# A change to a kernel

A Trainium2 kernel in raw Bass. Each change is traced through the code before it is run; then its result is given, and at the end why.

## The inputs

From the reference program:

~~~python
D_MODEL = 1024
BATCH = 1
SEQ = 1024
DEPTH = 2
DEC_BATCH = 8
DEC_SEQ = 4
PAST_LEN = 4096
PAGE_SIZE = 128
N_MIXERS = 2
HEAD_DIM = 64
A_HEADS = 12
A_KV_HEADS = 4
A_GROUP = A_HEADS // A_KV_HEADS
WINDOW = 128
BLOCK = 128
W_BUF = min(WINDOW, PAST_LEN)
B_WIDTH = 768
B_GROUPS = 4
B_GROUP_DIM = B_WIDTH // B_GROUPS
CHUNK = 128
X_HEADS = 4
X_WIDTH = X_HEADS * HEAD_DIM
N_MEM = 256
D_FF = 2816
CONV_W = 3
N_A = (DEPTH + 1) // 2
N_B = DEPTH // 2
A_Q = A_HEADS * HEAD_DIM
A_KV = A_KV_HEADS * HEAD_DIM
A_IN = A_Q + 2 * A_KV + X_WIDTH
A_OUT = A_Q + X_WIDTH
B_IN = 2 * B_WIDTH + X_WIDTH
B_OUT = B_WIDTH + X_WIDTH
EPS = 1e-6
NEG = -1e30
kernel_name = 'swa_sink_gmlp_chunk_memattn_convffn_step'
~~~

The reference program's inputs, by name, type and shape:

~~~text
x_prompt: float32 [1, 1024, 1024]
x_sample: float32 [8, 4, 1024]
cache_win_k: float32 [1, 8, 128, 4, 64]
cache_win_v: float32 [1, 8, 128, 4, 64]
cache_mem_k: float32 [2, 8, 256, 4, 64]
cache_mem_v: float32 [2, 8, 256, 4, 64]
state_conv: float32 [2, 8, 2, 2816]
mem_prompt: float32 [1, 256, 1024]
norm1_g: float32 [2, 1024]
norm2_g: float32 [2, 1024]
mem_norm_g: float32 [2, 1024]
w_in_a: float32 [1, 1024, 1536]
q_norm_a: float32 [1, 64]
k_norm_a: float32 [1, 64]
sinks_a: float32 [1, 12]
w_out_a: float32 [1, 1024, 1024]
w_in_b: float32 [1, 1024, 1792]
v_norm_b: float32 [1, 768]
w_s_b: float32 [1, 4, 128, 128]
b_s_b: float32 [1, 4, 128]
w_out_b: float32 [1, 1024, 1024]
w_mem_kv: float32 [2, 1024, 512]
xq_norm: float32 [2, 64]
xk_norm: float32 [2, 64]
w_ffn_in: float32 [2, 1024, 5632]
conv_w: float32 [2, 3, 2816]
conv_b: float32 [2, 2816]
w_down: float32 [2, 2816, 1024]
~~~

## The kernel

This version passes the check below. Parts that the changes do not touch are left out, as marked.

~~~python
from contextlib import ExitStack
import concourse.bass as bass
from concourse import mybir
F32 = mybir.dt.float32
F32R = mybir.dt.float32r
ACT = mybir.ActivationFunctionType
ALU = mybir.AluOpType
AX = mybir.AxisListType.X
P = 128
D_MODEL = 1024
KD = D_MODEL // P
SEQ = 1024
# ... lines 13 to 44 left out
ALL_ROW = 20
NSEL = 11
N_SSQ = (KD - 1) * NCH
RING = 4
KEYS_S = BLOCK + TS
def unit_tiles(layer):
    return [8, 9, *range(8), 10, 11] if layer == 0 else [12, 13, *range(6, 12), *range(6)]
def stat_tiles(layer):
    return unit_tiles(layer)[0:10 if layer == 0 else 8]
NORM_ORDER = [*range(24, 30), *range(24)]
STAT_AT = {(3, 0): [0], (3, 1): [1], (3, 2): [2], (4, 1): [3], (5, 1): [4], (6, 1): [5], (7, 1): [6], (8, 1): [7],
           (11, 0): [8, 9]}
MEM_AT = {(6, 2): 2, (7, 0): 5, (7, 2): 3, (8, 0): 6}
SETS_AT = {9: [(0, 4), (1, 0), (1, 4), (2, 0), (2, 4), (3, 0)], 10: [(0, 4), (1, 0), (1, 4), (2, 0), (2, 4), (3, 0)],
           11: [(2, 4), (3, 0)]}
def set_at(u, c, k):
    at = SETS_AT.get(u, [])
    return 6 * (u - 9) + at.index((c, k)) if (c, k) in at else None
def piece(e):
    return e // KD, e % KD
FRONT = [("in", 0), ("in", 1)]
for _u in range(2, IN_A):
    FRONT.append(("in", _u))
    if _u < 6:
        FRONT += [("mem", 2 * (_u - 2)), ("mem", 2 * (_u - 2) + 1)]
X_LANDS = [0, 2, 4, 8, 16]
FRONT_RB = [6, 7, 5]
NORM_BANK = [6, 7, 5]
MEANS_AFTER = [1, 2, 9]
def mean_bank(u, c):
    return 6 + c if c < 2 else 3 * ((u + 1) % 2) + 2
FRONT_X = [(0, 0), (1, 0), (0, 1), (1, 1), (0, 2), (1, 2)]
def item_pairs(layer):
    out = [("mem", p, 2 * b) for p in range(2) for b in range(NB // 2)]
    if layer == 0:
        out += [("swa", q, 2 * b) for q in range(6) for b in range(NB // 2)]
    return out
def item(layer, n):
    kind, q, b = item_pairs(layer)[n // 2]
    return kind, q, b + n % 2
def down_bank(q, last):
    return (3 + (q + 1) % 5) if not last else [0, 1, 2, 6, 7][q] if q < 5 else 3 + q % 5
SAMPLE_AT = (5, 0)
PE_STEPS = ({0: "window scores", 1: "memory scores", 3: "window turn", 4: "new turn", 5: "memory turn",
             6: "window values", 7: "memory values", 8: "first outputs", 9: "last outputs"},
            {0: "memory scores", 3: "memory turn", 4: "memory values", 5: "last outputs"})
ACT_STEPS = ({1: "window exp", 2: "memory exp", 3: "window turn", 4: "new turn", 5: "memory turn",
              6: "window values", 7: "memory values"},
             {1: "memory exp", 3: "memory turn", 4: "memory values"})
DVE_STEPS = ({0: "window top", 1: "memory top", 2: "window sums", 3: "memory sums", 8: "first outputs",
              9: "last outputs"},
             {0: "memory top", 2: "memory sums", 5: "last outputs"})
# ... lines 97 to 102 stand in the diff
    return (8 if layer == 0 else 12) + p
def out_tile(layer, k):
    return k if k < 6 else mem_tile(layer, k - 6)
def hybrid_step(nc, d, o, slopes):
    ctx = ExitStack()
    with ctx:
        cursor = [(nc.sbuf_base + 31) // 32 * 32]
        def size(shape):
            n = 4
            for s in shape[1:]:
                n *= s
            return (n + 31) // 32 * 32
        def put(name, shape, dt=F32):
            t = nc.alloc_sbuf_tensor_at(name, shape, dt, offset=cursor[0])
            cursor[0] += size(shape)
            return t
        def sem(name):
            return ctx.enter_context(nc.semaphore(name))
        x = put("x", [P, KD, T])
        raw = put("raw", [P, 2, D_MODEL])
        w_hi = put("w_hi", [P, 2, D_MODEL], F32R)
        w_lo = put("w_lo", [P, 2, D_MODEL], F32R)
        ident = put("ident", [P, P])
        sel = put("sel", [P, NSEL, 32])
        gain = put("gain", [P, 6, KD])
        hgain = put("hgain", [P, 6])
        qgain = put("qgain", [P, 3])
        vgain = put("vgain", [P, 6])
        cols = put("cols", [P, 8])
        sink_p = put("sink_p", [P, 12])
        sink_s = put("sink_s", [P, 3])
        nsink_p = put("nsink_p", [P, 12])
        nsink_s = put("nsink_s", [P, 3])
        conv_c = put("conv_c", [P, 2, NF, 4])
        state_at = cursor[0]
        state_in = put("state_in", [P, NF, 16])
        state_out_at = cursor[0]
        state_out = put("state_out", [P, NF, 18])
        state_end = cursor[0]
        cursor[0] = state_at
        halves_a = put("halves_a", [P, P])
        ones_a = put("ones_a", [P, P])
        assert cursor[0] <= state_out_at
        cursor[0] = state_end
        mem_k = put("mem_k", [P, 4, N_MEM])
        mem_v = put("mem_v", [P, 2, 2, 256])
        h_at = cursor[0]
        h_hi = put("h_hi", [P, KD, T], F32R)
        h_lo = put("h_lo", [P, KD, T], F32R)
        r_at = cursor[0]
        cursor[0] = h_at
        s_k = put("s_k", [P, 2, DEC_BATCH, KEYS_S])
# ... lines 155 to 214 left out
        p_t = put("p_t", [P, 2, 2 * 2 * P])
# ... lines 216 to 228 left out
        p_t1 = put("p_t1", [P, 2, 2 * 2 * P])
# ... lines 230 to 259 left out
        assert stat_at >= rb_at and hole_end <= rstd_at - size([96, CH])
        rb = put("rb", [P, T])
        assert mix_at + size([P, 2, T]) <= rb_at and gate_at + size([P, 2, T]) <= rb_at
        assert end_a <= top and end_b <= top, (end_a, end_b, top)
        ps = ctx.enter_context(nc.psum_tensor("ps", [P, 8, 512], F32))
        def banks(b, n, width):
            return ps[:, b:b + n, :].rearrange("p b n -> p (b n)")[:, 0:width]
        consts = sem("consts_landed")
        consts2 = sem("sel_t_landed")
        gain_landed = sem("gain_landed")
        x_landed = [sem(f"x_landed{j}") for j in range(len(X_LANDS))]
        mem_landed = sem("mem_landed")
        state_landed = sem("state_landed")
        raw_landed = [sem(f"raw_landed{s}") for s in range(2)]
        hi_cut = sem("hi_cut")
        prepped = sem("units_prepared")
        proj = sem("chunks_projected")
        freed = [sem(f"chunks_taken{s}") for s in range(2)]
        squared = sem("squares_written")
        squared_x = sem("x_squares_written")
        added_x = sem("x_squares_added")
        first_landed, first_hi, first_lo = sem("first_half_landed"), sem("first_half_high"), sem("first_half_low")
        first_scaled = sem("first_units_scaled")
        ssq_added = sem("squares_added")
        ssq_sum = sem("square_sums")
        rooted = sem("roots_written")
        recip = sem("rstd_written")
        ones_made = sem("ones_made")
        sel_cut, z_hi = sem("sel_t_rounded"), sem("z_rstd_high_part")
        spread = sem("rstd_spread")
        rb_taken = sem("rstd_of_tokens_written")
        h_cut = sem("h_high_parts")
        h_ready = sem("h_low_parts")
        outs = sem("outputs_written")
        state_stored = sem("conv_state_written")
        neg = sem("constants_derived")
        v_stored = sem("window_v_stored")
        n_out = [0]
        mem_sqd, mem_add, mem_st, mem_root, mem_rs = (sem(f"mem_{n}") for n in
            ("squared", "squares_added", "stat", "root", "rstd"))
        mem_hc, mem_hr = (sem(f"mem_h_{n}") for n in ("high", "ready"))
        mem_rbt, mem_stored = sem("mem_rstd_of_tokens_written"), sem("mem_v_stored")
        mem_kn, mem_vt = sem("mem_k_normed"), sem("mem_v_turned")
        mem_vd = sem("mem_v_taken")
        mem_ksq = sem("mem_k_squared")
        mem_proj, mem_taken = sem("mem_projected"), sem("mem_projections_taken")
        mx = []
        gate_names = ("gate_in", "masked", "gate_turned", "gate_taken", "gate_mixed", "gate_biased", "gate_mult",
                      "gelud", "z_sq_added")
        local_names = ("z_spread", "turned", "turned_taken", "s_keys", "bias_made", "sink_put", "s_biased")
        for l in range(2):
            names = ("z_sq", "z_stat", "z_root", "z_rstd", "z_spread", "z_normed", "turned", "turned_taken",
# ... lines 312 to 318 stand in the diff
        a_pre, c0_done, conv1, conv_done, silued, c_scaled, g_cut, g_done = (
            [sem(f"{n}{l}") for l in range(2)] for n in
            ("prefix_copied", "conv_started", "conv_tap1", "conv_done", "silu_done", "silu_scaled", "g_high",
             "g_ready"))
        dn_done, dn_added = sem("down_projected"), sem("down_added")
        zeroed = sem("conv_padding_zeroed")
        st_copied = sem("conv_state_copied")
        CONST_LOADS = [("ident", ident), ("sel", sel), ("hgain", hgain), ("vgain", vgain),
                       ("cols", cols), ("sink_p", sink_p), ("sink_s", sink_s), ("conv_c", conv_c),
                       ("nd_p", nd_p), ("nd_s", nd_s)]
        NCONST = len(CONST_LOADS)
        block = ctx.enter_context(nc.Block())
        @block.sync
        def _(sp):
            def load_front(n):
                kind, q = FRONT[n]
                sp.dma_start(raw[:, n % 2], d["w"][S_INA + unit_tiles(0)[q] if kind == "in" else q]).then_inc(raw_landed[n % 2], 16)
            def load_x(j, ks, c):
                cs = slice(c * CH, (c + 1) * CH)
                sp.dma_start(x[:, ks, cs], d["x_t"][:, ks, cs]).then_inc(x_landed[j], 16)
            first = d["w"][S_INA + unit_tiles(0)[0]]
            sp.dma_start(raw[:, 0, 0:D_MODEL // 2], first[:, 0:D_MODEL // 2]).then_inc(first_landed, 16)
            load_x(0, slice(0, 2), 0)
            sp.dma_start(gain[:, :, :], d["gain"]).then_inc(gain_landed, 16)
            sp.dma_start(raw[:, 0, D_MODEL // 2:], first[:, D_MODEL // 2:]).then_inc(raw_landed[0], 16)
            load_x(1, slice(2, 4), 0)
            load_x(2, slice(4, KD), 0)
            load_front(1)
            load_x(3, slice(0, KD), 1)
            load_x(4, slice(0, KD), 2)
            for name, t in CONST_LOADS:
                sp.dma_start(t[:], d[name]).then_inc(consts, 16)
            sp.dma_start(mem_x[:, :, :], d["mem_t"]).then_inc(mem_landed, 16)
            sp.dma_start(sel_t[:, :, :], d["sel_t"]).then_inc(consts2, 16)
            for n in range(2, len(FRONT)):
                sp.wait_ge(prepped, n - 1)
                load_front(n)
            def stream(i0, i1):
                with sp.Fori(i0, i1) as i:
                    for s in range(2):
                        sp.wait_ge(prepped, 2 * i + s - 1)
                        sp.dma_start(raw[:, s:s + 1], d["w"][bass.ds(2 * i + s, 1)].rearrange("o p n -> p o n")) \
                          .then_inc(raw_landed[s], 16)
            stream(S_OUTA // 2, (S_OUTA + 2) // 2)
            m = mx[0]
            sp.wait_ge(proj, 3 * (R_INA + IN_A))
            for i in range(2):
                sp.dma_start(s_k[:, i, :, 0:BLOCK], d["s_k"][:, i]).then_inc(m["caches"], 16)
            sp.dma_start(s_mk[0][:, :, :, :], d["s_mk"][0]).then_inc(m["caches"], 16)
            sp.wait_ge(freed[0], 3 * ((R_INA + IN_A) // 2))
            sp.wait_ge(freed[1], 3 * ((R_INA + IN_A) // 2))
            sp.dma_start(o["win_v_p"], z[:, 10:12, T - BLOCK:T]).then_inc(v_stored, 16)
# ... lines 371 to 388 left out
        def _(pool):
# ... lines 390 to 443 left out
            for l in range(2):
# ... lines 445 to 455 left out
                def normalise(n):
# ... lines 457 to 462 left out
                    ins.then_inc(m["normed"], 1)
# ... lines 464 to 491 left out
                if l == 0:
# ... lines 493 to 500 left out
                    pool.wait_ge(mg["gate_in"], 16 * 4)
                    pool.affine_select(out=ws_t[:, :, :], in_=ws_t[:, :, :], compare_op=ALU.is_ge, fill=0.0, base=0,
                                       pattern=[[0, 4], [1, P]], channel_multiplier=-1).then_inc(mg["masked"], 1)
                    pool.affine_select(out=ws4[:, :, :], in_=ws4[:, :, :], compare_op=ALU.is_ge, fill=0.0, base=0,
                                       pattern=[[0, 4], [1, TS]], channel_multiplier=-1).then_inc(mg["masked"], 1)
# ... lines 506 to 510 left out
        def _(pe):
# ... lines 512 to 527 left out
            def unit(n, r, slot, w=None, early=None, after=None, cut=None, ws=None, inside=None):
                pe.wait_ge(prepped, n + 1)
                for c in range(NCH):
# ... lines 531 to 533 left out
                    if cut is not None:
                        chunk(slot, slot, c, CUT_ORDER[cut][AHEAD if c == 0 else 0:],
                              lambda k: pe.wait_ge(mx[cut]["o_done"], KD * c + CUT_ORDER[cut].index(k) + 1),
# ... lines 537 to 735 left out
            def gate(first_scores):
                m = mx[1]
                tiles = [("s", 0)] + [("p", b) for b in range(NB)]
                pe.wait_ge(m["masked"], 2)
# ... lines 740 to 761 left out
                            pe.wait_ge(freed[1], 3 * ((R_INB + IN_B) // 2))
                        if q == NB:
                            first_scores()
                        out = banks(4 - 2 * (q % 2), 2, 768)
                        ww = ws4 if kind == "s" else ws_t
                        for t in range(6):
                            for half in range(2):
                                grp = (2 * t + half) // 3
                                f0 = t * P + 64 * half
                                if (2 * t) // 3 == (2 * t + 1) // 3:
                                    if half == 0:
                                        mm = pe.matmul(out[:, t * P:t * P + w], vn_tok[0:w, q % 2, f0:f0 + P],
                                                       ww[:, grp, :], start=True, stop=True)
                                else:
                                    mm = pe.matmul(out[64 * half:64 * half + 64, t * P:t * P + w],
                                                   vn_tok[0:w, q % 2, f0:f0 + 64], ww[:, grp, :], start=True, stop=True)
                        mm.then_inc(m["gate_mixed"], 1)
            def prompt_attention(l):
                m = mx[l]
                pairs = item_pairs(l)
                se, pt = (s_exp, p_t) if l == 0 else (s_exp1, p_t1)
                M = len(pairs)
                def scores(n):
                    kind, q, b = item(l, n)
                    if n >= 2:
                        pe.wait_ge(m["ready"] if item(l, n - 2)[0] == "swa" else m["exped"], n - 1)
                    q0 = TS + b * BLOCK
                    for part in range(2):
                        for half in range(2):
                            rows, lanes = slice(64 * half, 64 * half + 64), slice(64 * part, 64 * part + 64)
                            out = ps[lanes, 2 * (n % 2) + half]
                            if kind == "swa":
                                w0, w1 = max(BLOCK if b == 0 else 0, 64 * part), 192 + 64 * part
                                keys = z[rows, 6 + q // 3, q0 - BLOCK + w0:q0 - BLOCK + w1]
                            else:
                                w0, w1 = 0, 256
                                keys = mem_k[rows, 2 * l + q, :]
                            tile = q if kind == "swa" else mem_tile(l, q)
                            mm = pe.matmul(out[:, w0:w1], z[rows, tile, q0 + 64 * part:q0 + 64 * part + 64], keys,
                                           start=True, stop=True)
                    mm.then_inc(m["scored"], 1)
                def first_outputs():
                    pe.wait_ge(prepped, (S_OUTA, S_OUTB)[l] + 1)
                    pe.wait_ge(m["exped"], 2 * M)
                    pe.wait_ge(freed[0], 3 * ((R_OUTA, R_OUTB)[l] // 2))
                    chunk(0, 0, 0, CUT_ORDER[l][0:AHEAD],
                          lambda k: pe.wait_ge(m["o_done"], CUT_ORDER[l].index(k) + 1), last=False)
                def turn(n):
                    kind, q, b = item(l, n)
                    pe.wait_ge(m["normed"], n + 1)
                    if n == 0 and l == 0:
                        pe.wait_ge(m["turned_taken"], 2)
# ... lines 814 to 820 stand in the diff
                            for part in range(2):
                                rows = slice(64 * part, 64 * part + 64)
                                mm = pe.transpose(ps[:, 4 + part, at:at + 64],
                                                  se[rows, n % RING, half, kc * P:(kc + 1) * P], ident[rows, rows])
# ... lines 825 to 831 stand in the diff
                    for kc in range(kc0, 2):
                        for half in range(2):
                            if kind == "swa":
                                g = 2 * (q // 3) + half
                                vals = v_tok[:, b - 1 + kc, g * HD:(g + 1) * HD]
                            else:
                                vals = mem_v[:, l, kc, (2 * q + half) * HD:(2 * q + half + 1) * HD]
                            at = (kc * 2 + half) * P
                            o0 = (n % 2) * P
                            mm = pe.matmul(ps[64 * half:64 * half + 64, 6, o0:o0 + P], vals, pt[:, n % 2, at:at + P],
                                           start=(kc == kc0), stop=(kc == 1))
                    if n % 2 == 1:
                        mm.then_inc(m["pv"], 1)
                def turn_values(q):
                    bank = 4 + q if q < 2 else 7
                    if q >= 2:
                        pe.wait_ge(m["turned_taken"], q + 2)
                    for b in (2 * q, 2 * q + 1):
                        for t in range(2):
                            at = ((b % 2) * 2 + t) * P
                            mm = pe.transpose(ps[:, bank, at:at + P], z[:, 10 + t, TS + b * BLOCK:TS + (b + 1) * BLOCK],
                                              ident[:, :])
                    mm.then_inc(m["turned"], 1)
                def turn_sample_rows():
                    pe.wait_ge(m["z_normed"], 30)
                    for t in range(2):
                        pe.transpose(ps[0:TS, 7, t * P:(t + 1) * P], z[:, 6 + t, 0:TS], ident[:, :])
                    for t in range(2):
                        mm = pe.transpose(ps[0:TS, 7, (2 + t) * P:(3 + t) * P], z[:, 10 + t, 0:TS], ident[:, :])
                    mm.then_inc(m["turned"], 1)
                if l == 0:
                    pe.wait_ge(mem_vd, 2)
                    pe.wait_ge(freed[0], 3 * ((R_INA + IN_A) // 2))
                    pe.wait_ge(freed[1], 3 * ((R_INA + IN_A) // 2))
                    scores(0)
                    scores(1)
                    z_set(14)
                    turn_values(0)
                    turn_values(1)
                    scores(2)
                    scores(3)
                if l == 1:
                    gate(lambda: scores(0))
                    pe.wait_ge(m["gate_biased"], NB)
                for it in range(0 if l == 1 else 2, M + 2):
                    if l == 0 and it == 2:
                        turn(0)
                        turn(1)
                    if it < M and (l == 0 or it > 0):
                        scores(2 * it)
                    if it >= 2 and (l == 1 or it > 2):
                        turn(2 * (it - 2))
                        turn(2 * (it - 2) + 1)
                    if it == M + 1:
                        first_outputs()
                    if it < M:
# ... lines 888 to 1003 left out
        def _(act):
            def scopy(out, in_):
                return act.activation(out, in_, ACT.Copy)
            def high_of_unit(n, slot, dst, free=None, turn=None):
# ... lines 1008 to 1012 left out
                scopy(dst, raw[:, slot]).then_inc(hi_cut, 1)
# ... lines 1014 to 1028 left out
            def front_root(beside):
# ... lines 1030 to 1033 left out
                for c in range(NCH):
                    act.wait_ge(spread, c + 1)
                    scopy(rb[:, c * CH:(c + 1) * CH], ps[:, FRONT_RB[c], 0:CH]).then_inc(rb_taken, 1)
# ... lines 1037 to 1065 left out
            scopy(w_hi[:, 0, 0:D_MODEL // 2], raw[:, 0, 0:D_MODEL // 2]).then_inc(first_hi, 1)
            act.wait_ge(gain_landed, 16)
            for e in range(KD * NCH):
                if e == 2:
                    act.wait_ge(raw_landed[0], 16)
                    scopy(w_hi[:, 0, D_MODEL // 2:], raw[:, 0, D_MODEL // 2:]).then_inc(hi_cut, 1)
                if e == KD:
                    act.wait_ge(raw_landed[1], 16)
                    scopy(w_hi[:, 1, 0:D_MODEL // 2], raw[:, 1, 0:D_MODEL // 2]).then_inc(first_hi, 1)
                    scopy(w_hi[:, 1, D_MODEL // 2:], raw[:, 1, D_MODEL // 2:]).then_inc(hi_cut, 1)
# ... lines 1076 to 1106 left out
            def memory_step(u):
# ... lines 1108 to 1112 left out
                if u in (5, 6):
                    l = u - 5
                    act.wait_ge(mem_vt, l + 1)
                    scopy(mem_v[:, l, :, :], ps[:, 7, :].rearrange("p (k f) -> p k f", k=2)).then_inc(mem_vd, 1)
# ... lines 1117 to 1120 left out
            def sample_step(l, step):
                m = mx[l]
                ss = s_stat if l == 0 else s_stat1
                def spread_batches(at, n, src):
                    dst = sp_pad[:, at:at + n, :].rearrange("p j (c u r) -> p (j c) u r", c=4, u=4)
                    scopy(dst[:, :, 0:4:3, :], src.rearrange("p (q b r) -> p q b r", b=2, r=16)) \
                        .then_inc(m["s_turned_taken"], 1)
                if step == "window exp":
                    act.wait_ge(m["s_max"], 1)
                    for j in range(3):
                        v = s_p[:, j, 0:KEYS_S]
                        act.activation(v, v, ACT.Exp, bias=ss[:, 1, j:j + 1], accum_out=ss[:, 2, j:j + 1])
                    act.activation(ss[:, 4, 0:3], ss[:, 3, 0:3], ACT.Exp).then_inc(m["s_exped"], 1)
                if step == "memory exp":
                    act.wait_ge(m["s_max"], 2 if l == 0 else 1)
                    act.activation(s_p[:, 3, :], ps[:, 7, 0:N_MEM], ACT.Exp, bias=ss[:, 1, 3:4],
                                   accum_out=ss[:, 2, 3:4]).then_inc(m["s_exped"], 1)
                if step == "window turn":
                    act.wait_ge(m["ppad_zeroed"], 1)
                    act.wait_ge(m["s_turned"], 1)
                    spread_batches(0, 3, ps[:, 7, 0:384])
                if step == "new turn":
                    act.wait_ge(m["s_turned"], 2)
                    scopy(sp_new[:, :, :], ps[0:TS, 7, 0:384].rearrange("p (j n) -> p j n", j=3)) \
                        .then_inc(m["s_turned_taken"], 1)
                if step == "memory turn":
                    act.wait_ge(m["ppad_zeroed"], 1)
                    act.wait_ge(m["s_turned"], 3 if l == 0 else 1)
                    spread_batches(3, 2, ps[:, 7, 0:256])
                if step == "window values":
                    act.wait_ge(m["s_pv"], 1)
                    scopy(s_p[:, 0:2, :].rearrange("p j n -> p (j n)"), ps[:, 7, :]).then_inc(m["s_o_taken"], 1)
                if step == "memory values":
                    act.wait_ge(m["s_pv"], 2 if l == 0 else 1)
                    if l == 0:
                        scopy(s_p[:, 2:4, :].rearrange("p j n -> p (j n)"), ps[:, 7, :]).then_inc(m["s_o_taken"], 1)
                    else:
                        scopy(s_p[:, 3, :], ps[:, 7, 256:512]).then_inc(m["s_o_taken"], 1)
            def prompt_attention(l):
                m = mx[l]
                se, pt, st = (s_exp, p_t, stat) if l == 0 else (s_exp1, p_t1, stat1)
                M = len(item_pairs(l))
                def exps(n):
                    kind, q, b = item(l, n)
                    act.wait_ge(m["ready"], n + 1)
                    if l == 1 and n == 0:
                        act.wait_ge(m["gate_mixed"], NB)
                    if l == 1 and n in (1, 2):
                        act.wait_ge(m["gate_mult"], NB + n - 1)
                    if n >= RING:
                        act.wait_ge(m["pturned"], n - RING + 1)
                    w0 = BLOCK if kind == "swa" and b == 0 else 0
                    for half in range(2):
                        if kind == "swa":
                            dst, src, sign = se[:, n % RING, half, w0:257], s_raw[:, n % 2, half, w0:257], -1.0
                        else:
                            dst, src, sign = se[:, n % RING, half, 0:256], ps[:, 2 * (n % 2) + half, 0:256], 1.0
                        ins = act.activation(dst, src, ACT.Exp, bias=st[:, n % 4, 0, half:half + 1], scale=sign,
                                             accum_out=st[:, n % 4, 1, half:half + 1])
# ... lines 1180 to 1185 stand in the diff
                    if n % 2 == 0:
                        act.wait_ge(m["pturned"], n + 2)
                    if n >= 2:
                        act.wait_ge(m["pv"], n // 2)
                    at = (n % 2) * 256
                    scopy(pt[:, n % 2, b0 * P:4 * P].rearrange("p (b r k) -> p r b k", r=2, k=64),
                          ps[:, 4:6, at + 64 * b0:at + 256].rearrange("p r (b k) -> p r b k", k=64)) \
                        .then_inc(m["pturned_taken"], 1)
                def cut(e):
                    c, k = e // KD, CUT_ORDER[l][e % KD]
                    if e == 0:
                        act.wait_ge(m["s_pv_taken"], 2 if l == 0 else 1)
                        if l == 1:
                            act.wait_ge(m["gate_mult"], NB + 1)
                    if k >= 6:
                        act.wait_ge(m["o_taken"], 4 * (k - 5))
                    elif l == 0:
                        act.wait_ge(m["o_taken"], 8 + 4 * (k + 1))
                    cs = slice(c * CH, (c + 1) * CH)
                    scopy(h_hi[:, k, cs], z[:, out_tile(l, k), cs]).then_inc(m["o_cut"], 1)
                def take_values(q):
                    act.wait_ge(m["turned"], q + 1 if q < 2 else q + 2)
                    scopy(v_tok[:, 2 * q:2 * q + 2, :].rearrange("p b n -> p (b n)"), ps[:, 4 + q if q < 2 else 7, :]) \
                        .then_inc(m["turned_taken"], 1)
                if l == 0:
                    exps(0)
                    take_values(0)
                    exps(1)
                    take_values(1)
                    exps(2)
                    take(0)
                    take(1)
                    exps(3)
                for it in range(0 if l == 1 else 2, M + 2):
                    if it >= 2 and (l == 1 or it > 2):
                        take(2 * (it - 2))
                        take(2 * (it - 2) + 1)
                    if it < M:
                        exps(2 * it)
                        exps(2 * it + 1)
                    if l == 0 and it == 2:
                        act.wait_ge(m["turned"], 3)
                        scopy(k_tok[:, :], ps[0:TS, 7, 0:256]).then_inc(m["turned_taken"], 1)
                        scopy(v_tok[0:TS, NB, :], ps[0:TS, 7, 256:512]).then_inc(m["turned_taken"], 1)
                    if l == 0 and it in (3, 4):
                        take_values(it - 1)
                    sample_step(l, step_of(ACT_STEPS, l, it))
                    if it >= M:
                        for e in range(4 * (it - M), min(4 * (it - M) + 4, 7)):
                            cut(e)
                for e in range(7, KD * NCH):
                    cut(e)
            def ffn(l):
                r0 = R_FFN[l]
                def tap2(f, r, s, wide):
                    ab = a_buf[:, s]
                    act.wait_ge(freed[0], 3 * r + 3)
                    if wide:
                        act.wait_ge(freed[1], 3 * r - 3)
# ... lines 1245 to 1255 left out
                def high(f, r, s, dn):
                    for c in range(NCH):
# ... lines 1258 to 1261 left out
                        scopy(g_hi[:, s, c * CH:(c + 1) * CH], g_f[:, c * CH:(c + 1) * CH]).then_inc(g_cut[l], 1)
# ... lines 1263 to 1326 left out
            for l in range(2):
# ... lines 1328 to 1330 left out
                if l == 1:
                    norm_root(2, S_INB + 2, r0 + 2)
                    for name, t in (("ws_t", ws_t), ("ws4", ws4), ("bb", bb), ("bb4", bb4)):
                        act.dma_start(t[:, :, :], d[name]).then_inc(m["gate_in"], 16)
                for n, (kind, u) in enumerate(FRONT if l == 0 else [("in", v) for v in range(IN_B)]):
# ... lines 1336 to 1359 left out
                    if l == 0:
                        if u == 5:
                            act.wait_ge(consts2, 16)
                            scopy(sel_r[:, :, :], sel_t[:, 0:SEL_ALL, :]).then_inc(sel_cut, 1)
# ... lines 1364 to 1381 left out
                if l == 1:
                    for n in range(NB + 1):
# ... lines 1384 to 1387 left out
                        scopy(vn_tok[0:w, n % 2, :], banks(6 * (n % 2), 2, 768)[0:w]).then_inc(m["gate_taken"], 1)
# ... lines 1389 to 1440 left out
        def _(dve):
# ... lines 1442 to 1601 left out
                m = mx[0]
                dve.wait_ge(m["z_root"], j + 1)
                dve.reciprocal(rstd[:, :], root[:, :]).then_inc(z_hi, 1)
                dve.wait_ge(z_hi, 2 * j + 1)
                dve.tensor_copy(rstd_hi[:, :], rstd[:, :]).then_inc(z_hi, 1)
                dve.wait_ge(z_hi, 2 * j + 2)
                TT(rstd_lo[:, :], rstd[:, :], rstd_hi[:, :].bitcast(F32), ALU.subtract).then_inc(m["z_rstd"], 1)
            def prompt_attention(l):
                m = mx[l]
                pairs = item_pairs(l)
                st = stat if l == 0 else stat1
                M = len(pairs)
                def sample_queries(j):
                    if j == 0:
                        for i in range(2):
                            ins = dve.tensor_copy(s_k[:, i, :, BLOCK:KEYS_S],
                                                  z[:, 6 + i, 0:TS][:, None, :].to_broadcast([P, DEC_BATCH, TS]))
                        ins.then_inc(m["s_keys"], 1)
                        dve.wait_ge(m["qpad_zeroed"], 1)
                    ins = fill(0, j, lambda i: 3 * i + j)
                    if j == 2:
                        ins.then_inc(m["qpad_filled"], 1)
                def top(n):
                    kind, q, b = item(l, n)
                    s4 = n % 4
                    if n >= 4:
                        dve.wait_ge(m["normed"], n - 3)
                    if kind == "swa":
                        i, j = q // 3, q % 3
                        if n >= 2:
                            dve.wait_ge(m["exped"], n - 1)
                        if b < 2:
                            dve.tensor_copy(s_raw[:, n % 2, :, 256:257],
                                            nsink_p[:, 6 * i + j:6 * i + j + 4:3].rearrange("p (h o) -> p h o", o=1)) \
                                .then_inc(m["sink_put"], 1)
                        if b == 0:
                            dve.wait_ge(m["bias_made"], 2 * q + 2)
                        dve.wait_ge(m["scored"], n + 1)
                        w0 = BLOCK if b == 0 else 0
                        for half in range(2):
                            head = 6 * i + 3 * half + j
                            ins = dve.tensor_tensor_reduce(
                                out=s_raw[:, n % 2, half, w0:256], in0=ps[:, 2 * (n % 2) + half, w0:256],
                                in1=bias[:, q % 2, half, w0:256], scale=-1.0, scalar=nsink_p[:, head:head + 1],
                                op0=ALU.add, op1=ALU.min, accum_out=st[:, s4, 0, half:half + 1])
                        if b < 2:
                            dve.wait_ge(m["sink_put"], 2 * q + b + 1)
                        ins.then_inc(m["ready"], 1)
                    else:
                        dve.wait_ge(m["scored"], n + 1)
                        src = ps[:, 2 * (n % 2):2 * (n % 2) + 2, 0:256]
                        dve.tensor_reduce(st[:, s4, 0, :], src, AX, ALU.max, negate=True).then_inc(m["ready"], 1)
# ... lines 1654 to 1659 stand in the diff
                    dve.wait_ge(m["pv"], p + 1)
                    dve.tensor_copy(z[:, q if kind == "swa" else mem_tile(l, q), t0:t0 + 2 * BLOCK],
                                    ps[:, 6, 0:2 * BLOCK]).then_inc(m["o_taken"], 1)
                def low(e):
                    c, k = e // KD, CUT_ORDER[l][e % KD]
                    cs = slice(c * CH, (c + 1) * CH)
                    dve.wait_ge(m["o_cut"], e + 1)
                    TT(h_lo[:, k, cs], z[:, out_tile(l, k), cs], h_hi[:, k, cs].bitcast(F32), ALU.subtract) \
                        .then_inc(m["o_done"], 1)
                def gate():
                    def bias(q, w):
                        mv = mixed[:, (q + 1) % 2, :].rearrange("p (t n) -> p t n", t=6)[:, :, 0:w]
                        dve.wait_ge(m["gate_mixed"], q + 1)
                        if q >= 2:
                            dve.wait_ge(m["gate_mult"], q - 1)
                        src = banks(4 - 2 * (q % 2), 2, 768).rearrange("p (t n) -> p t n", t=6)[:, :, 0:w]
                        TT(mv, src, (bb4 if q == 0 else bb)[:, :, :], ALU.add).then_inc(m["gate_biased"], 1)
                    def multiply(q, w):
                        t0 = 0 if q == 0 else TS + (q - 1) * BLOCK
                        mv = mixed[:, (q + 1) % 2, :].rearrange("p (t n) -> p t n", t=6)[:, :, 0:w]
                        dve.wait_ge(m["gate_biased"], q + 1)
                        zz = z[:, 0:6, t0:t0 + w]
                        TT(zz, mv, zz, ALU.mult).then_inc(m["gate_mult"], 1)
                    dve.wait_ge(m["gate_in"], 16 * 4)
                    dve.wait_ge(m["gelud"], 12)
                    for q in range(NB + 1):
                        w = TS if q == 0 else BLOCK
                        if q == NB // 2:
                            dve.wait_ge(m["qpad_zeroed"], 1)
                            fill(1, 0, lambda i: 12 + i).then_inc(m["qpad_filled"], 1)
                        if q == NB:
                            top(0)
                        bias(q, w)
                        if q == NB:
                            top(1)
                        multiply(q, w)
                if l == 1:
                    gate()
                if l == 0:
                    top(0)
                    top(1)
                    z_norm(14)
                    scale(0)
                    top(2)
                    scale(1)
                    top(3)
                    dve.wait_ge(m["z_normed"], 30)
                for it in range(0 if l == 1 else 2, M + 3):
                    if 1 <= it <= M:
                        scale(2 * it - 2)
                    if it >= 3:
                        out(it - 3)
                    if it < M and (l == 0 or it > 0):
# ... lines 1713 to 1718 stand in the diff
                        sample_queries(it - 2)
                    sample_step(l, step_of(DVE_STEPS, l, it))
                    if it >= M:
                        for e in range(4 * (it - M), min(4 * (it - M) + 4, 7)):
                            low(e)
                for e in range(7, KD * NCH):
                    low(e)
            def ffn(l):
                r0 = R_FFN[l]
                h = r0 // 2
                v = lambda ap: ap.rearrange("p (b t) -> p b t", b=DEC_BATCH)
                def pieces(f, r, s):
                    ab = a_buf[:, s]
                    cs, cp = c_buf[:, s, 0:TS], c_buf[:, s, TS:T]
                    cc = conv_c[:, l, bass.ds(f, 1), :].rearrange("p o c -> p (o c)")
                    def tap(j, where, s_, val):
                        def run():
                            dve.wait_ge(s_, val)
                            if where == "p":
                                ins = STT(out=cp, in0=ab[:, 48 + j:48 + j + SEQ], scalar=cc[:, j:j + 1], in1=cp,
                                          op0=ALU.mult, op1=ALU.add)
                            else:
                                ins = STT(out=v(cs), in0=v(ab[:, 0:48])[:, :, j:j + DEC_SEQ], scalar=cc[:, j:j + 1],
                                          in1=v(cs), op0=ALU.mult, op1=ALU.add)
                            if j == 1:
                                ins.then_inc(conv1[l], 1)
                            elif where == "s":
                                ins.then_inc(conv_done[l], 1)
                        return run
                    def state():
                        dve.wait_ge(c0_done[l], f + 1)
                        dve.wait_ge(state_landed, 16 * (l + 1))
                        dve.tensor_copy(v(ab[:, 0:48])[:, :, 0:2],
                                        state_in[:, bass.ds(f, 1), :].rearrange("p o (b t) -> p (o b) t",
                                                                                b=DEC_BATCH)).then_inc(a_pre[l], 1)
                        so = state_out[:, bass.ds(f, 1), :]
                        dve.tensor_copy(so[:, :, 0:16].rearrange("p o (b t) -> p (o b) t", b=DEC_BATCH),
                                        v(ab[:, 0:48])[:, :, 4:6])
                        dve.tensor_copy(so[:, :, 16:18].rearrange("p o t -> p (o t)"),
                                        ab[:, 48 + SEQ:50 + SEQ]).then_inc(st_copied, 1)
                    def first():
                        state()
                        tap(1, "p", c0_done[l], f + 1)()
                    def second():
                        tap(1, "s", a_pre[l], f + 1)()
                    return [first, second, tap(0, "p", conv1[l], 2 * f + 2), tap(0, "s", conv1[l], 2 * f + 2)]
                def take(f, r, s, wide):
                    ab = a_buf[:, s]
                    for c in range(NCH):
                        dve.wait_ge(proj, 6 * r + c + 1)
                        if c == 0 and wide:
                            dve.wait_ge(conv_done[l], f - 1)
# ... lines 1771 to 2053 left out
~~~

## The check

Each version is built for the chip and then run in the instruction-level simulator with its race detector on. The run must end, and the outputs must be finite and agree with the reference within bounds. A version can fail by a data race, a semaphore race, a deadlock, NaN or inf, wrong values, a read of memory that it has not written, or a refusal by the build. The simulator fills memory that was never written with NaN and refuses most reads of bytes that still belong to an earlier tile.

## Change 1, to the kernel above

~~~diff
--- before.py
+++ after.py
@@ -97,6 +97,10 @@
 POOL_STEPS = ({2: "window norm", 3: "memory norm"}, {2: "memory norm"})
 AHEAD = 2
 CUT_ORDER = ([6, 7, 0, 1, 2, 3, 4, 5], [0, 1, 2, 3, 4, 5, 6, 7])
+def by_vector(layer, n):
+    return n % 2 == 1 and n < 16 and n >= (3 if layer == 0 else 1)
+def copies(layer, n, vector):
+    return sum(by_vector(layer, e) == vector for e in range(n))
 def step_of(steps, layer, it):
     return steps[layer].get(it - SAMPLE_AT[layer])
 def mem_tile(layer, p):
@@ -312,7 +316,7 @@
                      "caches", "qpad_zeroed", "qpad_filled", "s_scores", "s_biased", "s_max", "s_exped", "s_recip",
                      "s_normed", "s_turned", "s_turned_taken", "ppad_zeroed", "s_pv", "s_o_taken", "s_o_turned", "s_pv_taken",
                      "s_keys", "scored", "bias_made", "sink_put", "ready", "exped", "recip",
-                     "normed", "pturned", "pturned_taken", "pv", "o_taken", "o_cut", "o_done", "gate_in", "masked",
+                     "normed", "pturned", "pturned_taken", "pturned_odd", "pv", "o_taken", "o_cut", "o_done", "gate_in", "masked",
                      "gate_turned", "gate_taken", "gate_mixed", "gate_biased", "gate_mult", "gelud", "z_sq_added")
             mx.append({n: sem(f"{n}{l}") for n in names
                        if n not in (gate_names if l == 0 else local_names)})
@@ -814,7 +818,9 @@
                     if n == 0 and l == 1:
                         pe.wait_ge(m["gate_biased"], NB + 1)
                     if n >= 2 and n % 2 == 0:
-                        pe.wait_ge(m["pturned_taken"], n)
+                        pe.wait_ge(m["pturned_taken"], copies(l, n, False))
+                        if copies(l, n, True):
+                            pe.wait_ge(m["pturned_odd"], copies(l, n, True))
                     for kc in range(1 if kind == "swa" and b == 0 else 0, 2):
                         for half in range(2):
                             at = (n % 2) * 256 + (kc * 2 + half) * 64
@@ -825,7 +831,10 @@
                     mm.then_inc(m["pturned"], 1)
                 def values(n):
                     kind, q, b = item(l, n)
-                    pe.wait_ge(m["pturned_taken"], n + 1)
+                    if by_vector(l, n):
+                        pe.wait_ge(m["pturned_odd"], copies(l, n + 1, True))
+                    else:
+                        pe.wait_ge(m["pturned_taken"], copies(l, n + 1, False))
                     if n % 2 == 0 and n >= 2:
                         pe.wait_ge(m["o_taken"], n // 2)
                     kc0 = 1 if kind == "swa" and b == 0 else 0
@@ -1180,6 +1189,8 @@
                     ins.then_inc(m["exped"], 1)
                 def take(n):
                     kind, q, b = item(l, n)
+                    if by_vector(l, n):
+                        return
                     b0 = 2 if kind == "swa" and b == 0 else 0
                     if n == 16 and l == 0:
                         act.wait_ge(v_stored, 16)
@@ -1654,6 +1665,15 @@
                 def scale(n):
                     dve.wait_ge(m["exped"], n + 1)
                     dve.reciprocal(st[:, n % 4, 2, :], st[:, n % 4, 1, :]).then_inc(m["recip"], 1)
+                def take_odd(n):
+                    if not by_vector(l, n):
+                        return
+                    dve.wait_ge(m["pturned"], n + 1)
+                    if n >= 2:
+                        dve.wait_ge(m["pv"], n // 2)
+                    dve.tensor_copy((p_t if l == 0 else p_t1)[:, 1, :].rearrange("p (b r k) -> p r b k", r=2, k=64),
+                                    ps[:, 4:6, 256:512].rearrange("p r (b k) -> p r b k", k=64)) \
+                        .then_inc(m["pturned_odd"], 1)
                 def out(p):
                     kind, q, b = pairs[p]
                     t0 = TS + b * BLOCK
@@ -1713,6 +1733,8 @@
                         top(2 * it)
                     if 1 <= it <= M:
                         scale(2 * it - 1)
+                    if 2 <= it < M + 2:
+                        take_odd(2 * (it - 2) + 1)
                     if it < M and (l == 0 or it > 0):
                         top(2 * it + 1)
                     if l == 0 and 2 <= it < 5:
~~~

### Trace

1. The diff, hunk by hunk.
 - `by_vector` and `copies` are new helpers, evaluated when the kernel is built.
 - The semaphore list gains "pturned_odd", one per layer.
 - `turn` waits on two counts before rewriting PSUM banks 4 and 5.
 - `values` waits on one of the two counts before reading `pt`.
 - ACT's `take` returns early for some items.
 - DVE gains `take_odd`, which reads banks 4 and 5, columns 256:512, and writes `p_t[:, 1]` or `p_t1[:, 1]`.
 - The DVE loop calls it between `scale(2 * it - 1)` and `top(2 * it + 1)`.

2. Which items move? NB is SEQ/BLOCK = 8. Layer 0 has 2·4 memory pairs and then 6·4 window pairs, so M = 32; items 0..15 are memory. Layer 1 has M = 8, items 0..15, all memory. `by_vector` selects 3, 5, ..., 15 in layer 0 (seven) and 1, 3, ..., 15 in layer 1 (eight). No window item moves, so `b0 = 2` never applies to a moved copy. Leaving out `b0` is therefore exact.

3. Operands. `p_t[:, 1, :]` has 512 elements, split as b = 4, r = 2, k = 64. The source `ps[:, 4:6, 256:512]` is [P, 2, 4, 64]. Both views are ordered r, b, k, as in ACT's copy with `at` = 256. One input is in PSUM and the output is fp32 in SBUF, which the Trainium skill's PSUM page allows to VectorE. "pturned_odd" is not among `gate_names` or `local_names`, so both layers create it.

4. Counts in layer 0.
 - `turn(2)`: `copies(0,2,False)` = 2, no odd wait; takes 0 and 1 belong to ACT.
 - `turn(4)`: 3 on ACT (0, 1, 2) and 1 on DVE (3).
 - `turn(16)`: 9 and 7; `turn(62)`: 55 and 7.
 - `values(3)` waits for odd 1; `values(4)` for ACT 4 (0, 1, 2, 4); `values(17)` for ACT 18 − 7 = 11.

 Each count equals the increments through that item on its engine.

5. Counts in layer 1. `turn(2)` waits for 1 and 1; `turn(14)` for 7 and 7; `values(15)` for odd 8. Only DVE increments `pturned_odd`, and only ACT's attention copies increment `pturned_taken` in the printed lines. No wait can be met by a different increment.

6. Is `pt[:, 1]` overwritten while PE reads it? `take_odd(3)` waits `pv` ≥ 1, raised by `values(1)`, which itself waited for ACT's copy of item 1 in layer 0. That also orders the change of writer. `take_odd(15)` waits `pv` ≥ 7, raised by `values(13)`. Item 17 returns to ACT and waits `pv` ≥ 8, after `values(15)` has consumed DVE's last copy.

7. Is the first `p_t1` write early relative to buffers of the gate? The placement lines are left out, so an alias cannot be named. DVE's `scale(2)` at it = 2 precedes `take_odd(1)` and waits `exped` ≥ 3. That follows `exps(2)`, which waited `gate_mult` ≥ NB + 1, and `exps(0)`, which waited `gate_mixed` ≥ NB. ACT's former copy stood behind those same gate waits.

8. Can PE overwrite banks 4 and 5 under a reader? `take_odd(n)` waits `pturned` ≥ n + 1, so both turns of its pair are complete. ACT's even copy waits n + 2, the same value. The next even `turn` waits for both engines, and the odd `turn` follows it on PE. Every matrix write to the banks is ordered against both readers.

9. The new coincidence: may ACT and DVE read banks 4 and 5 together? In layer 1, `take(2)` and `take_odd(3)` both wait `pturned` ≥ 4, and no printed line orders them; columns are 0:256 and 256:512. The skill's PSUM page says that unsynchronised accesses by these engines to one bank and quadrant collide on hardware, reads against reads included. On silicon this is a genuine hazard, and disjoint columns do not remove it. For the simulator's verdict the question is whether a pair of reads counts as a race. No byte of the banks changes during the pair, and the outcome depends on no order as far as stored data goes. The check names bank conflicts without saying that two reads are included. This point stays open.

10. Deadlock, first and middle trips. At it, `take_odd(2it−3)` needs `turn(2it−3)`, which needs `normed`; `scale(2it−3)` was issued on DVE at it − 1. The turn needs the odd copy 2it−5, also issued at it − 1. The `pv` value it − 2 needs `values(2it−5)`, whose odd copy came one trip earlier. `values(2it−6)` needs `out(it−4)`, which stands ahead of that copy on DVE. No edge points to a later DVE instruction. `exps(2it)` needs `top(2it)`, which precedes `take_odd`.

11. Last trips in layer 1. At it = 8, `scale(15)` precedes `take_odd(13)`. At it = 9, `take_odd(15)` needs `turn(15)`, which needs `normed` 16 and odd count 7, both already supplied. The guard `it < M + 2` stops after 9. `out(7)` at it = 10 needs `pv` 8, from `values(15)` after odd count 8. `low(0..3)` at it = 8 need ACT's cuts, which follow `take(12)` and do not need item 15. The order closes.

12. Removed waits. For skipped items ACT loses only its odd-item `pv` wait; `exps` keeps its own `pturned` and gate waits, and `v_stored` is attached to item 16, which ACT still takes. The PE call sites of `values` lie in omitted lines and cannot be checked; the printed dependencies leave room for them in the same trip.

13. Weighing: counts, shapes, buffer reuse and progress all close. The riskiest access is DVE's read of banks 4 and 5 beside ACT's. The line `pe.wait_ge(m["pturned_odd"], copies(l, n, True))` closes it against writes, leaving only a read beside a read. A pass is forecast, with a bank-conflict report (B) as the main alternative.

Verdict before the run: it passes the check (chance of passing: 60 in 100).

### Result

The version failed with a data race.

~~~text
PsumBankConflict: PSUM bank conflict (core 0): DVE READ(ps) and the earlier Activation READ(ps) both use PSUM bank 4, partitions 0-31, and nothing orders them: the earlier instruction is Activation instruction #131 and engine DVE is only synchronized with Activation instructions through #128.
Prior Instruction I-9368 : ACT Activation wait:S[pv0]>=1 out=[dt.float32@p_t_107_set:[[1024, 128], [64, 2], [128, 4], [1, 64]]] in=[dt.float32@ps_set+2048:[[4096, 128], [512, 2], [1, 256]], 0, 1, 0] func=ActivationFunctionType.Copy  update:S[pturned_taken0]++1
Current Instruction I-11374 : DVE TensorCopy wait:S[pv0]>=1 out=[dt.float32@p_t_107_set+512:[[1024, 128], [64, 2], [128, 4], [1, 64]]] in=[dt.float32@ps_set+2304:[[4096, 128], [512, 2], [1, 256]]]  update:S[pturned_odd0]++1
~~~

## Trying a fix

Step 9 already found this: the message's two READs of `ps` bank 4 are `take(2)` and `take_odd(3)` (Activation #131; DVE knows #128). The added `take_odd` must wait for ACT's copy of item n − 1; `turn` already orders the next ACT copy.

~~~diff
--- before.py
+++ after.py
@@ -1670,4 +1670,5 @@
                         return
                     dve.wait_ge(m["pturned"], n + 1)
+                    dve.wait_ge(m["pturned_taken"], copies(l, n, False))
                     if n >= 2:
                         dve.wait_ge(m["pv"], n // 2)
~~~

The wait is 3 for item 3 in layer 0 and 1 for item 1 in layer 1, each met by ACT's copy of item n − 1. ACT issues that copy first in the same trip, and nothing before it needs a later DVE instruction, so no cycle appears. The reverse order runs through `pturned_odd`, the next `turn` and `pturned`. The remaining risk is a hidden conflict from left-out lines, which seems small. Chance of passing: 88 in 100.

The patched version passed the check.

The run confirms that ordering each odd copy behind ACT's preceding even copy clears the conflict and ends without deadlock; it was not run on a chip. The patch cures the fault, since both copies read banks 4 and 5. It gives up the overlap within a pair, while DVE still takes the fifteen odd items. The printed lines show no other place to mend.

## Why change 1 failed

The deciding rule is in the Trainium skill's PSUM page: two different engines may not access one bank and quadrant at once, reads against reads included. Before the change, ACT made both copies of a pair in its own order, so no second reader existed. On a chip an overlap raises `PSUM_COLLISION`, and colliding readers mostly get wrong data.

The trace in hindsight. Step 9 went wrong in its weighing. It found the pair and cited the correct rule, then asked whether "a pair of reads counts as a race" and left it open on the ground that "No byte of the banks changes during the pair". That tests for data dependence, while the rule is about access to a bank. Its sentence that the check names bank conflicts is also false: the check as printed lists a data race and does not mention PSUM banks. The skill page that the step cited gave enough to expect a failure. Step 13 then demoted it to "only a read beside a read".

Step 9 took its example from layer 1; the run reported the same unordered pair in layer 0. Step 8's claim covers PE's writes against each reader and stands. Step 6's first case is also right: `pv` ≥ 1 orders DVE behind the copies of items 0 and 1, but not behind item 2's; the patched version adds that order. Step 10's reasoning on progress still holds with the added wait, because ACT issues the even copy first in its trip.

To carry over. When a change lets a second engine access a PSUM bank, compare banks and 32-partition quadrants, not columns, and look for an order between the two accesses, direct or through a third engine, even if both only read.
